# A change to a kernel

A Trainium2 kernel in raw Bass. Each change is traced through the code before it is run; then its result is given, and at the end why.

## The inputs

From the reference program:

~~~python
D_MODEL = 1024
BATCH = 1
SEQ = 2048
DEPTH = 2
N_MIXERS = 2
N_ATTN_LAYERS = (DEPTH + 1) // 2
N_REC_LAYERS = DEPTH // 2
HEAD_DIM = 64
N_HEADS = D_MODEL // HEAD_DIM
N_KV_HEADS = 2
GROUP = N_HEADS // N_KV_HEADS
ATTN_WIDTH = N_HEADS * HEAD_DIM
KV_WIDTH = N_KV_HEADS * HEAD_DIM
ATTN_IN = 2 * ATTN_WIDTH + 2 * KV_WIDTH
WINDOW = 128
ATTN_BLOCK = 128
ROPE_THETA = 500000.0
ROPE_DIM = HEAD_DIM // 4
REC_HEADS = 8
REC_KEY_DIM = 128
REC_VALUE_DIM = D_MODEL // REC_HEADS
FORGET_DIM = REC_HEADS * REC_KEY_DIM
REC_WIDTH = REC_HEADS * REC_VALUE_DIM
REC_IN = 2 * FORGET_DIM + 2 * REC_WIDTH
REC_CHUNK = 32
NORM_EPS = 1e-6
DEPTH_2 = 1
D_MIX = D_MODEL
GLA_HEADS = 4
GLA_DK = 64
GLA_DV = 128
GLA_KW = GLA_HEADS * GLA_DK
GLA_VW = GLA_HEADS * GLA_DV
GLA_GATE_RANK = 16
GLA_TAU = 16.0
GLA_CHUNK = 64
RWKV_HEAD = 64
RWKV_W = D_MIX - GLA_VW
RWKV_HEADS = RWKV_W // RWKV_HEAD
RWKV_DECAY_RANK = 64
RWKV_A_RANK = 64
RWKV_GN_EPS = 64e-5
GLA_IN = sum(GLA_SPLITS)
def setup_inputs(seed=0):
    out = dict(first_inputs(seed))
    for name, value in second_inputs(seed + 1).items():
        if name != "x":
            out[name + "_2"] = value
    return out
def setup_inputs(seed=0):
    import zlib
    import numpy as np
    out = dict(_drawn_inputs(seed))
    spreads = {}
    factors = {'attn_sinks': 5.612,
     'rec_gnorm_w': 3.957,
     'gla_gate_bias_2': 4.971,
     'gla_norm_w_2': 4.459,
     'rwkv_w_up_2': 4.257,
     'rwkv_a0_2': 6.77,
     'rwkv_k_k_2': 4.081,
     'rwkv_k_a_2': 3.382,
     'rwkv_ln_w_2': 4.76,
     'rwkv_ln_b_2': 22.312}
    for name, (base, spread) in spreads.items():
        noise = np.random.default_rng([zlib.crc32(name.encode()), seed]).standard_normal(out[name].shape)
        drawn = base * np.exp(spread * noise) if base else spread * noise
        out[name] = __import__('jax').numpy.asarray(drawn.astype(out[name].dtype))
    for name, factor in factors.items():
        out[name] = (out[name] * factor).astype(out[name].dtype)
    return out
~~~

## The kernel

This version passes the check below. Parts that the changes do not touch are left out, as marked.

~~~python
import itertools
from contextlib import ExitStack
import numpy as np
import concourse.bass as bass
from concourse import mybir
F32 = mybir.dt.float32
F32R = mybir.dt.float32r
I32 = mybir.dt.int32
I8 = mybir.dt.int8
ACT = mybir.ActivationFunctionType
ALU = mybir.AluOpType
AX = mybir.AxisListType
P = 128
T = 2048
D = 1024
NT = T // P
KC = D // P
G = 512
NG = T // G
# ... lines 20 to 58 left out
def constant_tables():
# ... lines 60 to 72 left out
    phases = {
        "common": {"ident": (s == t), "head_ones": (s // HD == t // HD), "ones": np.ones((P, P))},
        "attention": {"band": np.concatenate([np.where(t > s, 0.0, NEG), np.where(t <= s, 0.0, NEG)], 1),
                      "freq": np.tile(inv.astype(np.float32)[None, :], (P, NT))},
# ... lines 77 to 80 left out
    cols, spans, at, off = [], {}, {}, 0
    for phase, parts in phases.items():
        start, at[phase] = off, {}
        for name, a in parts.items():
# ... lines 85 to 87 left out
            cols.append(a)
# ... lines 89 to 95 left out
    return np.concatenate(cols, 1), spans, at, select
# ... lines 97 to 101 left out
class Steps:
    def __init__(self, sem, names, each):
        self.sem, self.names, self.each, self.n, self.base = sem, names, each, 0, 0
    def did(self, name):
        assert self.names[(self.n - self.base) % len(self.names)] == name, (name, self.names)
        self.n += 1
        return self.sem, self.each
    def by(self, name, unit=0):
        assert unit >= 0, (name, unit)
        return self.sem, self.each * (self.base + unit * len(self.names) + self.names.index(name) + 1)
    def end(self):
        return self.sem, self.each * self.n
class Banks:
    def __init__(self, aps):
        self.aps, self.order, self.place = aps, [], {}
    def take(self, *what):
        i = len(self.order)
        self.order.append(what)
        self.place[what] = self.aps[i % len(self.aps)]
        before = self.order[i - len(self.aps)] if i >= len(self.aps) else None
# ... lines 122 to 124 left out
def merge(*streams):
    live = [[gen, 0, count] for gen, count in streams if gen is not None]
    while live:
        s = min(live, key=lambda s: s[1] / s[2])
        if next(s[0], "end") == "end":
# ... lines 130 to 150 left out
class Core:
    def __init__(self, nc, ctx, ins, spans, at):
# ... lines 153 to 155 left out
        self.before, self.freed, self.ready, self.moved, self.last_store, self.banks_free, self.head = [], [], [], [], None, [], None
        self.bank = [ctx.enter_context(nc.psum_tensor(f"bank{i}", [P, 512], F32))[:, :] for i in range(8)]
# ... lines 158 to 160 left out
        self.hT, self.hT_cut = whole("hT"), self.second_name("hT_cut", KC * T, at_byte, KC)
        at_byte = nc.sbuf_base
        self.oT, self.oT_cut = whole("oT"), self.second_name("oT_cut", KC * T, at_byte, KC)
# ... lines 164 to 173 left out
    def second_name(self, name, words, at_byte, blocks):
        t = self.nc.alloc_sbuf_tensor_at(name, [P, words], F32R, offset=-(-at_byte // 32) * 32)
        return t[:, :].rearrange("p (c t) -> p c t", c=blocks)
# ... lines 177 to 182 left out
    def cols(self, name):
        o, w = COLUMNS[name]
        return self.columns[:, o:o + w]
# ... lines 186 to 195 left out
    def steps(self, name, *names, each=1):
# ... lines 197 to 200 left out
        if s not in self.every:
            self.every.append(s)
# ... lines 203 to 205 left out
    def phase(self, kept=()):
        self.before = [s.end() for s in self.every if s.n and s not in kept]
# ... lines 208 to 229 left out
def norm_steps(k):
    s = {"act": k.steps("norm_squares", "sq"), "dve": k.steps("norm_scale", "mean", "scaled"),
         "pool": k.steps("norm_root", "root"), "pe": k.steps("norm_turned", "t0", "t1"),
         "hT": k.steps("hT_written", "h0", "h1")}
# ... lines 234 to 236 left out
    b, before = banks.take(f"h{half}", tile)
# ... lines 238 to 243 left out
def keep_rows(k, S, banks, nw, tile, half):
    v = k.dve
    v.wait_ge(*S["pe"].by(f"t{half}", tile))
    v.tensor_tensor(k.hT[:, 4 * half:4 * half + 4, tile * P:(tile + 1) * P],
                    banks.at(f"h{half}", tile).rearrange("p (c t) -> p c t", c=4),
                    bc(nw[:, 4 * half:4 * half + 4], 2, P), ALU.mult).then_inc(*S["hT"].did(f"h{half}"))
def attention(k):
    k.phase()
    pe, a, v, pool, sp = k.pe, k.act, k.dve, k.pool, k.sp
    w_in = k.ins["attn_w_in"][0]
    x_in = k.ins["x"][0]
    WB, WN = 2 * P, 6
    blocks, of_rows = 9, 5
    PAIRS = blocks * KC // 2
    TICKS = NG * blocks * KC
    LEAD = 3
    U = 4 * NT
    cols = lambda g: slice(g * G, (g + 1) * G)
    rows_1 = k.room(KC * G).rearrange("p (c n) -> p c n", c=KC)
# ... lines 263 to 269 stand in the diff
    norm_room = [k.oT[:, :, cols(1)], k.hT[:, :, cols(2)], k.oT[:, :, cols(2)], k.hT[:, :, cols(1)]]
    room_of = lambda t: norm_room[t // 2 if t < 4 else 0 if t < 8 else t // 4]
    x_at = lambda t: room_of(t)[:, 2 * (t % 2):2 * (t % 2) + 2, :]
    h_at = lambda t: room_of(t)[:, 4 + 2 * (t % 2):6 + 2 * (t % 2), :]
    nw, st, zb, hb = k.room(KC), k.room(16), k.room(KC), k.room(KC)
    b_row, sinks = k.room(QKV), k.room(NH)
    cs, sn = k.room(NT * RH), k.room(NT * RH)
    pos_i = k.oT[:, 6, 3 * G:3 * G + NT].bitcast(I32)
    o, w = k.spans["attention"]
    k.tables["attention"] = k.room(w)
    band, freq = k.c("band", "attention"), k.c("freq", "attention")
    csv, snv = (x.rearrange("p (n f) -> p n f", f=RH) for x in (cs, sn))
# ... lines 282 to 286 left out
    th, ub = k.rooms(2, G), k.rooms(2, G)
    fb, banks = Banks(k.bank[0:4]), Banks(k.bank[4:8])
# ... lines 289 to 294 left out
    f_pe = k.steps("fill_products", "p")
    r_v = k.steps("qkv_rows", "a", "b")
    z_a, z_v = k.steps("z_tanh", "th"), k.steps("z_gated", "u", "o")
    l_v = k.steps("z_late", "m")
# ... lines 299 to 301 left out
    Qpe = k.steps("qkv_turned_products", "q0", "q1", "k")
# ... lines 303 to 307 left out
    d_v = k.steps("scores_divided", "sum", "rc", "p")
    t0_pe, t1_pe = k.steps("prob_turned_before", "t"), k.steps("prob_turned_own", "t")
    t0_a, t1_a = k.steps("probT_before", "t"), k.steps("probT_own", "t")
    o_pe, o_v = k.steps("values_products", "o"), k.steps("values_kept", "o")
    def taken(kind, n):
        at = {"h0": (N["hT"], "h0"), "h1": (N["hT"], "h1"), "q0": (Qa, "q0"), "q1": (Qa, "q1"), "k": (Qa, "k"),
              "s0": (s_v, "m0"), "s1": (s_v, "m1"), "t0": (t0_a, "t"), "t1": (t1_a, "t"), "o": (o_v, "o"),
              "ra": (r_v, "a"), "rb": (r_v, "b"), "z": (z_v, "u")}
        s, name = at[kind]
        return s.by(name, n - 4 if kind == "t0" else n)
    view = lambda u: (u // 4, u // 2 % 2, u % 2, P if u < 4 else 0)
# ... lines 319 to 325 stand in the diff
    ended = lambda m: f_pe.by("p", 4 * m + 3)
    kv_of = lambda t: kv_rows[t // 4 % 2][:, t % 4, :]
# ... lines 328 to 338 stand in the diff
        ahead[32 + 2 * c] = [("cut", 1, c)]
    beside = {}
    for g in (2, 3):
        for i in range(4):
# ... lines 343 to 349 stand in the diff
                does[name](*args)
        fill = does["fill"]()
        for name, *t in (("na", 0), ("na", 1), ("nb", 0), ("na", 2), ("nb", 1), ("na", 3), ("lead",), ("nb", 2), ("nb", 3)):
            do(name, *t)
        for c in range(KC):
            do("cut", 0, c)
        for n in range(64):
            next(fill)
            for event in ahead.get(n, ()):
                do(*event)
        went = 64
        for u in range(-2, U + 1):
# ... lines 362 to 382 left out
            if step == 2 and (u + 2) // 4 + 1 < NT:
                do("rope", (u + 2) // 4 + 1)
            if step == 3 and (u + 2) // 4 + 1 < NT:
                do("prep", (u + 2) // 4 + 1)
            for _ in range(left - 3):
                next(fill)
            for event in beside.get(u, ()):
                do(*event)
            if u == U - 1:
                run(fill)
    def on_sp():
        def load_x(t):
            if t >= 4:
# ... lines 396 to 402 stand in the diff
                "(c p) n -> p c n", p=P)).then_inc(*w_got[n % WN].did("in"))
        row = lambda out, src: sp.dma_start(out, src.unsqueeze(0).broadcast_to([P, src.shape[0]]))
        for t in range(4):
            load_x(t)
        for n in range(WN):
            load_w(n)
        sp.dma_start(pos_i, k.ins["positions"]).then_inc(*p_got.did("in"))
        sp.dma_start(k.tables["attention"], k.ins["table"][:, o:o + w]).then_inc(*t_got.did("in"))
        row(b_row, k.ins["attn_b_in"][0, 0:QKV]).then_inc(*b_got.did("in"))
        row(sinks, k.ins["attn_sinks"][0]).then_inc(*s_got.did("in"))
        for t in range(4, 6):
            load_x(t)
        tiles_behind = {12: (6,), 14: (7,), 41: (8, 9), 47: (10,), 51: (11,), 77: (12, 13), 83: (14,), 87: (15,)}
        for n in range(WN, NG * PAIRS):
# ... lines 417 to 419 left out
    def on_pe():
# ... lines 421 to 429 left out
        def fill():
            for m in range(NG * blocks):
                g, b = block_of(m)
                pair = []
                for name in names_of(m):
                    bank, before = fb.take(*name)
                    if before is not None:
                        pe.wait_ge(*taken(*before))
                    pair.append(bank)
                for c in range(KC):
                    n = 4 * m + c // 2
                    hi, lo = h_hi[g][:, c, :], k.hT_cut[:, c, cols(g)]
# ... lines 442 to 446 left out
                    if b < of_rows:
# ... lines 448 to 455 left out
                    if c % 2:
                        ins.then_inc(*f_pe.did("p"))
                    yield
        def prep(t):
            rows = q_rows[t // 4][:, 2 * (t % 4):2 * (t % 4) + 2, :]
            for half in range(2):
# ... lines 462 to 468 left out
                ins.then_inc(*Qpe.did(f"q{half}"))
# ... lines 470 to 475 left out
            ins.then_inc(*Qpe.did("k"))
        def scores(u):
# ... lines 478 to 481 left out
            for par in range(2):
# ... lines 483 to 485 left out
                pair.append(b)
# ... lines 487 to 503 left out
        def sums(u):
# ... lines 505 to 515 left out
            ins.then_inc(*o_pe.did("o"))
        in_turn(nb=nb, fill=fill, prep=prep, scores=scores, turn=turn, sums=sums)
    def on_act():
        def rounded(n):
            if n < NG * PAIRS:
# ... lines 521 to 527 left out
        def cut(g, c):
            if c == 0:
                a.wait_ge(*N["hT"].by("h1", 4 * g + 3))
                if g >= 2:
                    a.wait_ge(*ended(blocks * (g - 1) - 1))
            act(a, h_hi[g][:, c, :], k.hT[:, c, cols(g)], ACT.Copy).then_inc(*h_a.did("hi"))
        def tanh(m, i):
            g, b = block_of(m)
            if b < of_rows:
                return
            f = 2 * (b - of_rows) + i
# ... lines 539 to 542 left out
            if n >= 2:
                a.wait_ge(*z_v.by("o", n - 2))
# ... lines 545 to 548 left out
        def fill():
            for n in range(TICKS):
# ... lines 551 to 555 left out
            for i in range(2):
                tanh(NG * blocks - 1, i)
        def angles():
            for i, out in enumerate((sn, cs)):
                a.wait_ge(*rope_v.by(f"r4{i}"))
                act(a, out, k.oT[:, 7, 3 * NT * RH:4 * NT * RH], ACT.Sin).then_inc(*rope_a.did(("sin", "cos")[i]))
        def prep(t):
            for half in range(2):
                a.wait_ge(*Qpe.by(f"q{half}", t))
# ... lines 565 to 568 left out
            a.wait_ge(*Qpe.by("k", t))
# ... lines 570 to 580 left out
        def turn(u):
            for s in range(0 if u >= 4 else 1, 2):
# ... lines 583 to 586 left out
                if u >= 2 and s == (0 if u >= 4 else 1):
                    a.wait_ge(*o_pe.by("o", u - 2))
                act(a, probT4(u)[:, s], banks.at(f"t{s}", u).rearrange("p (h q) -> p h q", h=QUAD),
                    ACT.Copy).then_inc(*(t1_a if s else t0_a).did("t"))
        in_turn(na=na, lead=lead, cut=cut, fill=fill, angles=angles, prep=prep, scores=scores, turn=turn)
    def on_pool():
# ... lines 593 to 596 left out
        def rest(n):
            if n < NG * PAIRS:
# ... lines 599 to 605 left out
        def fill():
            for n in range(TICKS):
# ... lines 608 to 611 left out
    def on_dve():
        def angles():
            n = NT * RH
            pos, ang, turn, red = (k.oT[:, 7, i * n:(i + 1) * n] for i in range(4))
            v.wait_ge(*p_got.by("in"))
            v.tensor_copy(pos[:, 0:NT], pos_i).then_inc(*rope_v.did("pos"))
            v.wait_ge(*t_got.by("in"))
            v.wait_ge(*rope_v.by("pos"))
            v.tensor_tensor(ang.rearrange("p (n f) -> p n f", f=RH), freq.rearrange("p (n f) -> p n f", f=RH),
                            bc(pos[:, 0:NT], 2, RH), ALU.mult).then_inc(*rope_v.did("ang"))
# ... lines 622 to 647 left out
            ts(v, st[:, s0 + 1:s0 + 2], st[:, s0:s0 + 1], 1.0 / D, ALU.mult, EPS, ALU.add).then_inc(*N["dve"].did("mean"))
            v.wait_ge(*N["pool"].by("root", t))
            ts(v, h_at(t), x_at(t), st[:, s0 + 2:s0 + 3], ALU.mult).then_inc(*N["dve"].did("scaled"))
        def nb(t):
            for half in range(2):
                keep_rows(k, N, banks, nw, t, half)
        def cut(g, c):
            v.wait_ge(*h_a.by("hi", KC * g + c))
            v.tensor_tensor(k.hT_cut[:, c, cols(g)], k.hT[:, c, cols(g)], h_hi[g][:, c, :], ALU.subtract).then_inc(*h_v.did("lo"))
        def kept(m, i):
            g, b = block_of(m)
# ... lines 659 to 664 stand in the diff
                        v.wait_ge(*o_pe.by("o", 16 * (g - 1) + 3))
                    out = kv_rows[g % 2][:, 2 * i:2 * i + 2, :]
                else:
                    out = q_rows[g].rearrange("p (i c) (d n) -> p i c d n", i=4, d=2)[:, 2 * i:2 * i + 2, b // 2, b % 2, :]
                name, n = names_of(m)[i]
                v.tensor_tensor(out, fb.at(name, n).rearrange("p (i n) -> p i n", i=2),
                                bc(b_row[:, b * WB:(b + 1) * WB], 1, 2), ALU.add).then_inc(*r_v.did("ab"[i]))
# ... lines 672 to 682 stand in the diff
                    t0, t1 = waiting[f // 2][0], waiting[f // 2][-1] + 1
                    o2 = k.oT[:, f - 1:f + 1, t0 * P:t1 * P]
                    v.wait_ge(*z_v.by("o", n))
                    v.wait_ge(*o_v.by("o", 4 * (t1 - 1) + f // 2))
                    v.tensor_tensor(o2, o2, z_late[:, f - 1:f + 1, t0 * P - 3 * G:t1 * P - 3 * G], ALU.mult).then_inc(*l_v.did("m"))
        def fill():
            for n in range(TICKS):
                if n >= 8 and n % 8 in (1, 2):
                    kept(n // 8 - 1, n % 8 - 1)
                yield
            for i in range(2):
                kept(NG * blocks - 1, i)
        def rope(t):
            if t == 0:
                v.wait_ge(*rope_a.by("cos"))
            q = q_rows[t // 4][:, 2 * (t % 4):2 * (t % 4) + 2, :].rearrange("p c (h d) -> p c h d", d=HD)[:, :, :, 0:ROPE]
# ... lines 699 to 704 left out
            v.wait_ge(*r_v.by("b", of_rows * (t // 4) + of_rows - 1))
# ... lines 706 to 717 left out
            if t:
                v.wait_ge(*Qpe.by("k", t - 1))
# ... lines 720 to 722 left out
            mx, ng, rs, se, dn, rc = stats(u)
            lo = view(u)[3]
            v.wait_ge(*s_a.by("sink", u))
            v.tensor_tensor(dn, rs, se, ALU.add).then_inc(*d_v.did("sum"))
            v.wait_ge(*d_v.by("sum", u))
            v.reciprocal(rc, dn).then_inc(*d_v.did("rc"))
            v.wait_ge(*d_v.by("rc", u))
            for h in range(QUAD):
                d = ts(v, prob4(u)[:, h, lo:], prob4(u)[:, h, lo:], rc[:, h:h + 1], ALU.mult, 0.5, ALU.mult)
            d.then_inc(*d_v.did("p"))
        def values(u):
# ... lines 734 to 743 stand in the diff
                v.tensor_tensor(out, bank, z_late[:, blk:blk + 2, t * P - 3 * G:(t + 1) * P - 3 * G], ALU.mult).then_inc(*o_v.did("o"))
            else:
                waiting[blk // 2].append(t)
                v.wait_ge(*o_pe.by("o", u))
                v.tensor_copy(out, bank).then_inc(*o_v.did("o"))
        def scores(u):
            mx, ng, rs, se, dn, rc = stats(u)
            t, g, quad, lo = view(u)
            h0 = GRP * g + QUAD * quad
            if u == 0:
                v.wait_ge(*s_got.by("in"))
# ... lines 755 to 767 left out
            v.tensor_tensor(se, sinks[:, h0:h0 + QUAD], mx, ALU.subtract).then_inc(*s_v.did("se"))
        gated, waiting = set(), [[] for _ in range(4)]
        v.tensor_copy(nw, k.cols("pre0")).then_inc(*set_v.did("nw"))
        v.tensor_copy(zb, k.cols("att_zb")).then_inc(*set_v.did("zb"))
        v.wait_ge(*set_v.by("zb"))
        ts(v, hb, zb, 0.5, ALU.mult).then_inc(*set_v.did("hb"))
        v.wait_ge(*set_v.by("hb"))
        in_turn(na=na, nb=nb, cut=cut, fill=fill, angles=angles, rope=rope, divide=divide, values=values, scores=scores)
    k.settle(pe, a, v, pool, sp)
    on_sp()
    on_pe()
# ... lines 779 to 785 stand in the diff
    early, later = [c for c, _ in k.freed], [c for c in range(KC) if c not in freed]
    k.phase()
    pe, a, v, pool, sp = k.pe, k.act, k.dve, k.pool, k.sp
    pairs, pairs_cut = (x.rearrange("p (c s n) -> p c s n", c=KC, s=2) for x in k.room_cut(2 * KC * D))
    wo, wo_lo, wo_hi = pairs[:, :, 0], pairs_cut[:, :, 0], pairs_cut[:, :, 1]
    rows = [(name, k.room(D), src) for name, src in (("b", bias), ("p", post_w), ("l", last_w)) if src is not None]
    row = {name: at for name, at, _ in rows}
    nw = k.room(KC) if next_w is not None else None
    x_at, y_at, junk, st = k.rooms(2, D), k.rooms(2, D), k.room(D), k.room(16)
    part = lambda ap, t: ap[:, :, t * P:(t + 1) * P]
    banks = Banks(k.bank)
# ... lines 797 to 800 left out
    for s in stored:
        if s not in k.stores:
            k.stores.append(s)
    h_kept = [k.loads(f"h{g}_moved") for g in range(NG)] if h_out is not None else None
# ... lines 805 to 820 left out
    N = {"pe": k.steps("norm_turned", "t0", "t1"), "hT": k.steps("hT_written", "h0", "h1")}
    def taken(kind, n):
        if kind[0] == "m":
            return y_ok.by("y" + kind[1], n)
        return N["hT"].by(kind, n)
    def last_use(i):
        return taken(*[what for n, what in enumerate(banks.order) if n % len(k.bank) == i][-1])
    def in_turn(cut, first, rest, ahead=None):
        for t in range(NT):
            if t + 2 < NT:
                cut(t + 2)
# ... lines 832 to 836 left out
        rest(NT - 1)
    def nothing(t):
        pass
    def on_sp():
# ... lines 841 to 846 left out
        def rest(t):
# ... lines 848 to 850 left out
            elif t < NT - 1:
                store(t)
        def store(t):
            sp.wait_ge(*s_v.by("new", t))
            sp.dma_start(x_out[t * P:(t + 1) * P, :], x_at[t % 2]).then_inc(*stored[t % 2].did("in"))
            if h_out is not None and t % 4 == 3:
                g = t // 4
                sp.wait_ge(*N["hT"].by("h1", t))
                sp.dma_start(h_out[:, :, g * G:(g + 1) * G], k.hT[:, :, g * G:(g + 1) * G]).then_inc(*h_kept[g].did("in"))
        def last_store():
            store(NT - 1)
            return stored[(NT - 1) % 2].end()
        k.last_store = last_store
        for c in early + later:
            if c in freed:
                sp.wait_ge(*freed[c])
            elif c == later[0]:
# ... lines 868 to 872 left out
    def on_pe():
        def piece(t, c, n, b):
            return product(pe, b, (part(k.hT_cut, t)[:, c, :], part(k.oT_cut, t)[:, c, :]),
                           (wo_hi[:, c, n * 512:(n + 1) * 512], wo_lo[:, c, n * 512:(n + 1) * 512]),
                           start=(c == order[0]), stop=(c == order[-1]))
        def first(t):
            pe.wait_ge(*cut_by(t))
            if t == 0:
                pair = [banks.take(f"m{n}", t)[0] for n in range(2)]
                for c in order:
                    pe.wait_ge(*w_v.by("lo", order.index(c)))
                    for n in range(2):
                        ins = piece(t, c, n, pair[n])
                        if c == order[-1]:
                            ins.then_inc(*m_pe.did(f"m{n}"))
                return
            for n in range(2):
# ... lines 890 to 892 left out
                for c in order:
# ... lines 894 to 900 left out
        order = early + later
        k.settle(pe)
        in_turn(nothing, first, rest, ahead=lambda t: nxt.on_pe(t, last_use))
    def on_act():
        def cut(t):
            act(a, part(k.hT_cut, t), part(k.oT, t), ACT.Copy).then_inc(*c_a.did("hi"))
# ... lines 907 to 926 left out
        cut(0)
        for c in early[:2]:
            rounded(c)
        cut(1)
# ... lines 931 to 935 left out
        in_turn(cut, nothing, rest, ahead=lambda t: nxt.on_act(t))
    def on_pool():
        def cut(t):
            pool.wait_ge(*c_a.by("hi", t))
            pool.tensor_tensor(part(k.oT_cut, t), part(k.oT, t), part(k.hT_cut, t), ALU.subtract).then_inc(*c_p.did("lo"))
# ... lines 941 to 949 left out
        cut(1)
        k.settle(pool)
        in_turn(cut, nothing, rest, ahead=lambda t: nxt.on_pool(t))
    def on_dve():
# ... lines 954 to 988 left out
        v.tensor_tensor(part(k.oT_cut, 0), part(k.oT, 0), part(k.hT_cut, 0), ALU.subtract).then_inc(*c_v.did("lo"))
# ... lines 990 to 994 left out
        if next_w is not None:
            v.tensor_copy(nw, k.cols(next_w)).then_inc(*nw_ok.did("set"))
            v.wait_ge(*nw_ok.by("set"))
        v.wait_ge(*r_got.end())
        in_turn(nothing, nothing, rest, ahead=lambda t: nxt.on_dve(t))
    if head is not None:
        nxt = head(k, lambda t: m_pe.by("m1", t), lambda t: N["hT"].by("h1", t))
# ... lines 1002 to 1007 left out
    k.banks_free = [y_ok.end(), N["hT"].end()] if next_w is not None else []
    k.freed = [m_pe.end()]
    k.ready = [m_pe.end(), N["hT"].by("h1", 3)] if next_w is not None else []
    k.moved = [s.by("in") for s in h_kept] if h_out is not None else []
class RecurrenceHead:
    def __init__(self, k, products_of, rows_of):
        self.k, self.products_of, self.rows_of = k, products_of, rows_of
        self.order = ((1, "f"), (0, "q"))
        self.got = {i: k.loads(f"wr{i}_loaded") for i, _ in self.order}
        self.rounded = {i: k.steps(f"wr{i}_rounded", "hi") for i, _ in self.order}
        self.rest = {i: k.steps(f"wr{i}_rest", "lo") for i, _ in self.order}
# ... lines 1019 to 1022 left out
        self.raw = {i: column(k.oT, 2 * n) for n, (i, _) in enumerate(self.order)}
        self.lo = {i: column(k.oT_cut, 2 * n) for n, (i, _) in enumerate(self.order)}
        self.hi = {i: column(k.oT_cut, 2 * n + 1) for n, (i, _) in enumerate(self.order)}
        self.h_hi, self.h, self.h_lo = k.oT_cut[:, :, 2 * G:3 * G], k.hT[:, :, 0:G], k.hT_cut[:, :, 0:G]
    def on_sp(self, t):
        if t == 5:
            self.k.sp.wait_ge(*self.products_of(3))
            for i, _ in self.order:
                src = self.k.columns_of(self.k.ins["rec_w_in"][0], i * D, RK)
                self.k.sp.dma_start(self.raw[i], src).then_inc(*self.got[i].did("in"))
    def on_act(self, t):
        a = self.k.act
        if t in (7, 8):
            i = self.order[t - 7][0]
# ... lines 1037 to 1044 left out
    def on_pool(self, t):
        pool = self.k.pool
        if 8 <= t < 12:
            i = self.order[(t - 8) // 2][0]
# ... lines 1049 to 1060 left out
    def on_pe(self, t, last_use):
        pe = self.k.pe
        if t < NT - 1:
            return
        for n, (i, name) in enumerate(self.order):
            pe.wait_ge(*last_use(n))
            pe.wait_ge(*self.rest[i].by("lo"))
            for c in range(KC):
                if n == 0:
                    pe.wait_ge(*self.h_v.by("lo", c))
                ins = product(pe, self.k.bank[n], (self.hi[i][:, c, :], self.lo[i][:, c, :]),
                              (self.h_hi[:, c, :], self.h_lo[:, c, :]), start=(c == 0), stop=(c == KC - 1))
            ins.then_inc(*self.products.did(name))
def recurrence(k):
    freed, head, banks_free = k.freed, k.head, k.banks_free
    early = [i for i, _ in head.order]
# ... lines 1077 to 1091 left out
    sel, sel_at = k.room(width // 4).bitcast(I8), k.oT[:, 0:4, G:G + width // 4]
# ... lines 1093 to 1096 left out
    fb, kb = Banks(k.bank[0:4]), Banks(k.bank[4:8])
# ... lines 1098 to 1100 left out
    hi_of = lambda g: (k.oT_cut if g < NG // 2 else k.hT_cut)[:, :, ((g + NG // 2) % NG) * G:((g + NG // 2) % NG + 1) * G]
    cols = lambda g: slice(g * G, (g + 1) * G)
# ... lines 1103 to 1142 left out
    def on_sp():
# ... lines 1144 to 1148 left out
        for done in freed:
# ... lines 1150 to 1153 left out
        k.before.append(k.last_store())
# ... lines 1155 to 1160 left out
    def on_pe():
        def project(i, name, u):
# ... lines 1163 to 1169 left out
            for c in range(KC):
                if h == 0 and i == 1:
                    pe.wait_ge(*h_v.by("lo", g * KC + c))
                ins = product(pe, b, (hi[:, c, :], lo[:, c, :]), (hi_of(g)[:, c, :], k.hT_cut[:, c, cols(g)]),
# ... lines 1174 to 1277 left out
    def place_states():
        i = 0
        for u in range(UN):
            h, g = unit(u)
            for j in range(4):
                if j == 3 and g == NG // 2 - 1:
# ... lines 1284 to 1287 left out
    def old_state(u, j):
# ... lines 1289 to 1293 left out
        return kept[:, h * RK:(h + 1) * RK] if g == NG // 2 else places[u - 1, 3]
    def on_act():
# ... lines 1296 to 1298 left out
        def round_h(g, c, after=None):
            if after is not None:
                a.wait_ge(*Fpe.by("v", after))
            act(a, hi_of(g)[:, c, :], k.hT[:, c, cols(g)], ACT.Copy).then_inc(*h_a.did("hi"))
# ... lines 1303 to 1345 left out
        def back(u):
# ... lines 1347 to 1351 left out
            for l in range(LEVELS):
# ... lines 1353 to 1358 left out
                elif l + 2 == LEVELS:
# ... lines 1360 to 1386 left out
    def on_pool():
# ... lines 1388 to 1429 left out
        def back(u):
# ... lines 1431 to 1434 left out
            for l in range(LEVELS):
# ... lines 1436 to 1438 left out
                elif l + 2 == LEVELS:
# ... lines 1440 to 1452 left out
    def on_dve():
        def rest_h(g, c):
            v.wait_ge(*h_a.by("hi", g * KC + c))
            v.tensor_tensor(k.hT_cut[:, c, cols(g)], k.hT[:, c, cols(g)], hi_of(g)[:, c, :],
# ... lines 1457 to 1487 left out
        def back(u):
# ... lines 1489 to 1496 left out
            for l in range(LEVELS):
# ... lines 1498 to 1501 left out
                elif l + 2 == LEVELS:
# ... lines 1503 to 1535 left out
            stt(v, k.oT[:, h, cols(g)], e_of(u, 6), gn, z, ALU.mult, ALU.mult).then_inc(*Bv.did("out"))
# ... lines 1537 to 1541 left out
        v.tensor_copy(l0, k.cols("lb0")).then_inc(*set_v.did("lb0"))
        v.tensor_copy(l1, k.cols("lb1")).then_inc(*set_v.did("lb1"))
        v.tensor_copy(gn, k.cols("rec_gn")).then_inc(*set_v.did("gn"))
# ... lines 1545 to 1570 left out
    k.freed = [(i, Fpe.by(name, UN - 1)) for i, name in pieces]
    k.ready = [Fpe.by("v", UN - 2), Bv.by("out", UN // 2 - 1)]
def gla(k):
    freed = k.freed
# ... lines 1575 to 1577 left out
    fb, kb = Banks(k.bank[0:3]), Banks(k.bank[3:8])
# ... lines 1579 to 1600 left out
    units = [(g, p) for g in range(NG) for p in range(2)]
# ... lines 1602 to 1638 left out
    def in_turn(cut, front, gates, back):
        rounds = 10
        run(cut(0))
# ... lines 1642 to 1655 left out
    def on_sp():
# ... lines 1657 to 1668 left out
        for done in freed:
# ... lines 1670 to 1686 left out
    def on_pe():
        k.settle(pe)
        def bank(kind, u):
# ... lines 1690 to 1698 left out
        def lows(g):
            b = bank("low", g)
            if g == 0:
                pe.wait_ge(*g_got.by("in"))
            for c in range(KC):
                r = slice(32 * (c % 4), 32 * (c % 4) + 32)
                ins = pe.matmul(b[r, :], wg[:, c, :], k.hT[:, c, cols_of(g)], start=(c < 4), stop=(c >= 4))
            ins.then_inc(*l_pe.did("low"))
        def block(kind, u):
            g, p = units[u]
            n = index(kind, u)
            b = bank(kind, u)
            pe.wait_ge(*w_p.by("lo", n))
            for c in range(KC):
# ... lines 1713 to 1716 left out
                elif kind == "z1":
                    ins.then_inc(*Fpe.did(f"z1_{c}"))
                yield
        def gates(u):
            g, p = units[u]
            if p == 1 and g + 1 < NG:
# ... lines 1723 to 1725 left out
        def front(u):
            g, p = units[u]
            b = bank("g", u)
# ... lines 1729 to 1734 left out
            for n in range(2):
                b = bank(f"v{n}", u)
# ... lines 1737 to 1804 left out
    def on_act():
# ... lines 1806 to 1825 left out
        def round_h(g, c):
            if g in (1, 2):
                a.wait_ge(*Fpe.by("z1" if c == KC - 1 else f"z1_{c}", 2 * g - 1))
            act(a, hi_of(g, c), k.hT[:, c, cols_of(g)], ACT.Copy).then_inc(*h_a.did("hi"))
        def cut(g):
# ... lines 1831 to 1876 left out
        def gates(u):
            g, p = units[u]
            turns = p == 1 and g + 1 < NG
# ... lines 1880 to 1914 left out
        run(cut(0))
        low_kept(0)
        a.wait_ge(*set_v.by("st"))
        in_turn(lambda g: cut(g) if g else nothing(), front, gates, back)
# ... lines 1919 to 1958 left out
    def on_dve():
# ... lines 1960 to 1962 left out
        def rest_h(g, c):
            v.wait_ge(*h_a.by("hi", g * KC + c))
            v.tensor_tensor(lo_of(g, c), k.hT[:, c, cols_of(g)], hi_of(g, c), ALU.subtract).then_inc(*h_v.did("lo"))
        def cut(g):
# ... lines 1967 to 2002 left out
        def gates(u):
            g, p = units[u]
            def gated(h):
                v.wait_ge(*Fa.by(f"th{h}", u))
                stt(v, k.oT[:, 2 * p + h, cols_of(g)], tz, 1.0, fb.at(f"z{h}", u), ALU.add, ALU.mult).then_inc(*Fv.did(f"z{h}"))
            yield from ticks(8)
            gated(0)
            if p == 1 and g + 1 < NG:
                yield from cut(g + 1)
# ... lines 2012 to 2014 left out
        def back(u):
# ... lines 2016 to 2035 left out
            for h in range(2):
# ... lines 2037 to 2041 left out
                stt(v, k.oT[:, 2 * p + h, cols_of(g)], n_at[h], gn, k.oT[:, 2 * p + h, cols_of(g)], ALU.mult, ALU.mult).then_inc(*Bv.did(f"out{h}"))
# ... lines 2043 to 2045 left out
        run(cut(0))
        v.tensor_copy(bias, k.cols("gla_b")).then_inc(*set_v.did("bias"))
        v.tensor_copy(gn, k.cols("gla_gn")).then_inc(*set_v.did("gn"))
# ... lines 2049 to 2056 left out
        in_turn(lambda g: cut(g) if g else nothing(), front, gates, back)
# ... lines 2058 to 2062 left out
    k.freed = [(c, Fpe.by("v1", UN - 1)) for c in range(2)] + [
        (2 + (BN - 4 + i) % 3, Fpe.by(kinds[i], UN - 1)) for i in (1, 2, 3)]
    k.ready = [Fpe.by("z1", UN - 1), Bv.by("out1", 1)]
def delta_rule(k, h_saved):
    freed, ready, moved = k.freed, k.ready, k.moved
    k.phase()
    nc, pe, a, v, pool, sp = k.nc, k.pe, k.act, k.dve, k.pool, k.sp
    fb, cb, sb = Banks(k.bank[0:2]), Banks(k.bank[2:4]), Banks(k.bank[4:8])
    w_in = k.ins["w_in_2"][0]
    spare = k.oT[:, 0:4, :].rearrange("p c t -> p (c t)")
# ... lines 2073 to 2083 left out
    wa, up, cols = room(G), room(512), room(80)
# ... lines 2085 to 2087 left out
    col = lambda name, i: cols[:, names[name] + i:names[name] + i + 1]
# ... lines 2089 to 2104 left out
    groups = [(g, p) for g in range(NG) for p in range(4)]
# ... lines 2106 to 2122 left out
    blocks = [("w", g, None) if p is None else (kind, g, p) for g in range(NG)
              for p, kind in [(None, "w")] + [(p, kind) for p in range(4) for kind in "krvz"]]
    index = {what: n for n, what in enumerate(blocks)}
# ... lines 2126 to 2130 left out
    h_got = [k.loads(f"h{g}_moved") for g in range(NG)]
    w_a, w_p = k.steps("wd_rounded", "hi"), k.steps("wd_rest", "lo")
    h_a, h_v = k.steps("h_rounded", "hi"), k.steps("h_rest", "lo")
    set_v = k.steps("delta_columns", "cols", "nm", "half", "kh", "k1", "left", *(f"kept{i}" for i in range(4)))
    g_pe, g_a, g_v = k.steps("gates_products", "w"), k.steps("gates_scalar", "0", "1", "2", "tanh"), k.steps("gates_vector", "w")
    Fpe = k.steps("d_front_products", "k", "w0", "a0", "r", "ss", "v", "z_0", "z_1", "bn", *(f"z_{c}" for c in range(2, KC - 1)), "z")
    Fa = k.steps("d_front_scalar", "k0", "k1", "k2", "w0", "a0", "gl", "kat", "av", "sq", "r0", "r1", "r2", "ln", "rs",
                 "al", "eb", "en", "end", "v0", "v1", "v2", "z")
# ... lines 2139 to 2159 left out
    def in_turn(cut, solve, scores, carry, front):
        rounds = 10
        run(cut(0))
# ... lines 2163 to 2191 left out
    def on_sp():
        for done in freed:
            sp.wait_ge(*done)
        for n, (kind, g, p) in enumerate(blocks):
            if n >= 3:
                sp.wait_ge(*block_done(blocks[n - 3]))
            sp.dma_start(raw[n % 3], k.columns_of(w_in, first_col[kind] + (p or 0) * P, P)).then_inc(*w_got[n % 3].did("in"))
            if n == 2:
                k.before.append(k.last_store())
# ... lines 2201 to 2205 left out
        for g in range(NG):
            sp.wait_ge(*moved[g])
            sp.dma_start(k.hT[:, :, cols_of(g)], h_saved[:, :, cols_of(g)]).then_inc(*h_got[g].did("in"))
    def on_pe():
        mm = pe.matmul
        k.settle(pe)
        def bank(from_ring, kind, n):
# ... lines 2213 to 2216 left out
        def block(kind, g, p, steps, mid={}):
            n = index[kind, g, p]
            b = bank(fb, kind, g if p is None else 4 * g + p)
            pe.wait_ge(*w_p.by("lo", n))
            for c in range(KC):
# ... lines 2222 to 2229 left out
                elif kind == "z":
                    ins.then_inc(*steps.did(f"z_{c}"))
                yield
        def front(i):
            u = i // 2
            g, p = groups[u]
            def gates():
# ... lines 2237 to 2241 left out
                b = [bank(sb, "w0", u), bank(cb, "a0", u)]
# ... lines 2243 to 2249 left out
            def squares():
                b = bank(cb, "ss", u)
                pe.wait_ge(*Fa.by("sq", u))
                mm(b, k.c("head_ones"), sq, start=True, stop=True).then_inc(*Fpe.did("ss"))
            def bonus():
                b = bank(cb, "bn", u)
# ... lines 2256 to 2269 left out
        def halve(l, s, ring, steps, came, t1, vec):
            b = bank(ring, f"l{l}a", s)
# ... lines 2272 to 2279 left out
            x4 = bank(ring, f"l{l}X", s)[:, 0:SW].rearrange("p (h j t) -> p h j t", h=2, j=2) if l < 5 else None
            z4 = bank(ring, f"l{l}Z", s)[:, 0:SW].rearrange("p (h j t) -> p h j t", h=2, j=2)
# ... lines 2282 to 2293 left out
        def scores(s):
# ... lines 2295 to 2297 left out
            for i, pair in enumerate(((alpha, beta), (kappa, vf_at[u % 2]))):
                b = bank(sb, f"tr{i}", s)
# ... lines 2300 to 2304 left out
            b2 = [bank(sb, f"m{h}", s).rearrange("p (i j n) -> p i j n", i=2, j=2) for h in range(2)]
# ... lines 2306 to 2312 left out
            b2 = [bank(sb, f"x{h}", s)[:, 0:SW].rearrange("p (m j t) -> p m j t", m=2, j=2) for h in range(2)]
# ... lines 2314 to 2324 left out
        def solve(s):
            tm, m, wu = tm5(s), m5(s), wu4
            b4 = bank(sb, "lk", s)[:, 0:SW].rearrange("p (j h t) -> p j h t", j=2, h=2)
# ... lines 2328 to 2336 left out
            b4 = bank(sb, "wu", s).rearrange("p (j h n) -> p j h n", j=2, h=2)
# ... lines 2338 to 2346 left out
            b2 = [bank(sb, f"gu{c}", s)[:, 0:SW].rearrange("p (j m t) -> p j m t", j=2, m=2) for c in range(2)]
# ... lines 2348 to 2358 left out
            b2 = [bank(sb, f"ry{c}", s)[:, 0:SW].rearrange("p (m j t) -> p m j t", m=2, j=2) for c in range(2)]
# ... lines 2360 to 2368 left out
        def carry(s):
            b = bank(cb, "c", s)
# ... lines 2371 to 2381 left out
            b = bank(cb, "y", s)
# ... lines 2383 to 2389 left out
            b = bank(cb, "mean", s)
# ... lines 2391 to 2393 left out
            b = bank(cb, "var", s)
# ... lines 2395 to 2398 left out
    def on_act():
        def split(n):
            if n < len(blocks):
                a.wait_ge(*w_got[n % 3].by("in", n // 3))
                if n >= 3:
                    a.wait_ge(*block_done(blocks[n - 3]))
# ... lines 2405 to 2413 left out
        def round_h(g, c):
# ... lines 2415 to 2418 left out
            act(a, hi_of(g, c), k.hT[:, c, cols_of(g)], ACT.Copy).then_inc(*h_a.did("hi"))
        def cut(g):
# ... lines 2421 to 2431 left out
        def front(i):
# ... lines 2433 to 2446 left out
            def decays():
# ... lines 2448 to 2456 left out
                act(a, ends[u % 4], eb.rearrange("p (n t) -> p n t", t=CH)[:, :, CH - 1], ACT.Copy).then_inc(*Fa.did("end"))
# ... lines 2458 to 2482 left out
            else:
                yield from block("v", g, p, {2: roots, 5: decays})
                keep("v")
                turn = p == 3 and g + 1 < NG
# ... lines 2487 to 2528 left out
        run(cut(0))
# ... lines 2530 to 2532 left out
    def on_pool():
        def split(n):
            if n < len(blocks):
# ... lines 2536 to 2573 left out
    def on_dve():
        def rest_h(g, c):
# ... lines 2576 to 2578 left out
            v.tensor_tensor(lo_of(g, c), k.hT[:, c, cols_of(g)], hi_of(g, c), ALU.subtract).then_inc(*h_v.did("lo"))
        def cut(g):
# ... lines 2581 to 2590 left out
        def front(i):
# ... lines 2592 to 2645 left out
            else:
# ... lines 2647 to 2649 left out
                yield from block({1: steps_in, 5: bonus}, g + 1 if p == 3 and g + 1 < NG else None)
                v.wait_ge(*Fa.by("z", u))
                stt(v, k.oT[:, 4 + p, cols_of(g)], tz, 1.0, fb.at("z", u), ALU.add, ALU.mult).then_inc(*Fv.did("z"))
# ... lines 2653 to 2703 left out
        def carry(s):
# ... lines 2705 to 2725 left out
            stt(v, k.oT[:, 4 + p, tok], y_at, 0.5, k.oT[:, 4 + p, tok], ALU.mult, ALU.mult).then_inc(*Cv.did("out"))
# ... lines 2727 to 2729 left out
        run(cut(0))
        k.settle(v)
        v.tensor_copy(cols[:, 0:off], k.columns[:, o0:o0 + off]).then_inc(*set_v.did("cols"))
        v.wait_ge(*set_v.by("cols"))
        ts(v, cols[:, off:off + 13], cols[:, 0:13], -1.0, ALU.mult, 1.0, ALU.add).then_inc(*set_v.did("nm"))
        ts(v, cols[:, names["w0"]:names["w0"] + 8], cols[:, names["w0"]:names["w0"] + 8], 0.5, ALU.mult).then_inc(*set_v.did("half"))
        ka = cols[:, names["ka"]:names["ka"] + 4]
        ts(v, cols[:, names["kh"]:names["kh"] + 4], ka, 0.5, ALU.mult).then_inc(*set_v.did("kh"))
        ts(v, cols[:, names["k1"]:names["k1"] + 4], ka, -0.5, ALU.mult, 1.0, ALU.add).then_inc(*set_v.did("k1"))
# ... lines 2739 to 2749 left out
    k.freed = [Fpe.by("z", UN - 1)]
def build(nc, ins, out, x1, x2, h2, spans, at):
    with ExitStack() as ctx:
# ... lines 2753 to 2763 left out
        for s in k.stores:
            k.sp.wait_ge(*s.end())
# ... lines 2766 to 2770 left out
def kernel(**inputs):
# ... lines 2772 to 2780 left out
    positions = np.ascontiguousarray(np.asarray(inputs["positions"]).reshape(NT, P).T)
# ... lines 2782 to 2792 left out
~~~

## The check

Each version is built for the chip and then run in the instruction-level simulator with its race detector on. The run must end, and the outputs must be finite and agree with the reference within bounds. A version can fail by a data race, a semaphore race, a deadlock, NaN or inf, wrong values, a read of memory that it has not written, or a refusal by the build. The simulator fills memory that was never written with NaN and refuses most reads of bytes that still belong to an earlier tile. The race detector takes semaphore waits and drains, with what follows from them, as order. Queue order serves between TensorE's matmuls and transposes, except in the row-tile case below; on another engine it does not order a compute instruction's write after an earlier compute instruction's read, whatever the distance. It also counts as data races, when nothing orders them, two engines on one PSUM bank and 32-partition quadrant, reads included; two matmuls from different row tiles of one tiling mode into one bank and quadrant; and two Pool instructions in which different Q7 cores both read or both write the same 16 partitions, the cores being counted from each operand's start partition. A wait on an engine's compute instruction covers its earlier compute instructions. Most reads of SBUF or PSUM bytes last written under another tensor's name are refused, padding included.

## Change 1, to the kernel above

~~~diff
--- before.py
+++ after.py
@@ -263,7 +263,7 @@
     w_at = [k.room_cut(2 * 2 * WB) for _ in range(WN)]
     raw = [x[0].rearrange("p (s c n) -> p s c n", s=2, c=2)[:, 0] for x in w_at]
     w_lo, w_hi = ([x[1].rearrange("p (s c n) -> p s c n", s=2, c=2)[:, s] for x in w_at] for s in range(2))
-    q_rows = [k.hT[:, :, cols(3)], rows_1, k.oT[:, :, cols(3)], k.hT[:, :, cols(0)]]
+    q_rows = [k.hT[:, :, cols(3)], rows_1, k.oT[:, :, cols(3)], rows_1]
     kv_rows = [k.room(4 * WB).rearrange("p (i n) -> p i n", i=4) for _ in range(2)]
     h_hi = [k.oT_cut[:, :, cols(2)], k.oT_cut[:, :, cols(3)], k.hT_cut[:, :, cols(0)], k.hT_cut[:, :, cols(1)]]
     z_late = k.hT[:, :, cols(2)]
@@ -319,7 +319,9 @@
     prob4 = lambda u: prob[u % 2].rearrange("p (h w) -> p h w", h=QUAD)
     probT4 = lambda u: probT[u % 2].rearrange("p (s h q) -> p s h q", s=2, h=QUAD)
     stats = lambda u: [stat[u % 3][:, i * QUAD:(i + 1) * QUAD] for i in range(6)]
-    block_of = lambda m: (m // blocks, m % blocks)
+    last_z = [(g, b) for g in (2, 3) for b in range(of_rows, blocks)]
+    order = [(g, b) for g in range(NG) for b in range(blocks) if (g, b) not in last_z] + last_z
+    block_of = lambda m: order[m]
     names_of = lambda m: ([("ra", block_of(m)[0] * of_rows + block_of(m)[1]), ("rb", block_of(m)[0] * of_rows + block_of(m)[1])]
                           if block_of(m)[1] < of_rows else
                           [("z", block_of(m)[0] * KC + 2 * (block_of(m)[1] - of_rows) + i) for i in range(2)])
@@ -328,11 +330,11 @@
     def due(u):
         if u < 0:
             return 64 + 4 * (u + 3)
-        if u < 32:
-            return 72 + (u + 1) * 9 // 2
-        if u < 43:
-            return 216 + (u - 31) * 40 // 11
-        return min(TICKS, 256 + (u - 42) * 32 // 19)
+        if u < 28:
+            return 72 + 4 * (u + 1)
+        if u < 44:
+            return 184 + (u - 27) * 40 // 16
+        return min(TICKS, 224 + (u - 43) * 64 // 20)
     ahead = {8: [("na", 4)], 11: [("na", 5), ("nb", 4)], 14: [("nb", 5)], 17: [("na", 6)], 20: [("na", 7), ("nb", 6)],
              23: [("nb", 7)], 26: [("angles",)], 50: [("rope", 0)], 54: [("prep", 0)]}
     for c in range(KC):
@@ -343,7 +345,7 @@
             beside.setdefault(16 * (g - 2) + 2 + 2 * i, []).append(("na", 4 * g + i))
             beside.setdefault(16 * (g - 2) + 3 + 2 * i, []).append(("nb", 4 * g + i))
         for c in range(KC):
-            beside.setdefault(16 * (g - 2) + 11 + c // 2, []).append(("cut", g, c))
+            beside.setdefault(16 * (g - 2) + (11 if g == 2 else 9) + c // 2, []).append(("cut", g, c))
     def in_turn(**does):
         def do(name, *args):
             if name in does:
@@ -396,7 +398,7 @@
                 sp.wait_ge(*N["dve"].by("scaled", t - 2))
             sp.dma_start(x_at(t), x_in[t * P:(t + 1) * P, :].rearrange("p (c n) -> p c n", c=2)).then_inc(*x_got[t % 4].did("in"))
         def load_w(n):
-            g, b, j = n // PAIRS, n % PAIRS // 4, n % 4
+            b, j = block_of(n // 4)[1], n % 4
             if n >= WN:
                 sp.wait_ge(*f_pe.by("p", n - WN))
             sp.dma_start(raw[n % WN], w_in[2 * j * P:(2 * j + 2) * P, b * WB:(b + 1) * WB].rearrange(
@@ -659,6 +661,8 @@
             if b < of_rows:
                 if m == 0 and i == 0:
                     v.wait_ge(*b_got.by("in"))
+                if g == NG - 1 and b == 0 and i == 0:
+                    v.wait_ge(*Qpe.by("k", 7))
                 v.wait_ge(*ended(m))
                 if b == of_rows - 1:
                     if g >= 2 and i == 0:
@@ -672,11 +676,15 @@
                 return
             f = 2 * (b - of_rows) + i
             n = g * KC + f
-            out = z_late[:, f, :] if g == NG - 1 else k.oT[:, f, cols(g)]
+            out = z_late[:, f, :] if g == NG - 1 else ub[n % 2] if g == 2 else k.oT[:, f, cols(g)]
             v.wait_ge(*z_a.by("th", n))
             ts(v, ub[n % 2], fb.at("z", n), zb[:, f:f + 1], ALU.add).then_inc(*z_v.did("u"))
             v.wait_ge(*z_v.by("u", n))
             stt(v, out, th[n % 2], 1.0, ub[n % 2], ALU.add, ALU.mult).then_inc(*z_v.did("o"))
+            if g == 2:
+                v.wait_ge(*z_v.by("o", n))
+                v.wait_ge(*o_v.by("o", 4 * (4 * g + 3) + f // 2))
+                v.tensor_tensor(k.oT[:, f, cols(g)], k.oT[:, f, cols(g)], ub[n % 2], ALU.mult).then_inc(*l_v.did("m"))
             if g == NG - 1 and i == 1:
                 gated.add(f // 2)
                 if waiting[f // 2]:
@@ -734,10 +742,13 @@
             t, g, quad, _ = view(u)
             blk = 4 * g + 2 * quad
             out, bank = k.oT[:, blk:blk + 2, t * P:(t + 1) * P], banks.at("o", u)[:, 0:2 * P].rearrange("p (j q) -> p j q", j=2)
-            if t // 4 < NG - 1:
+            if t // 4 < 2:
                 v.wait_ge(*z_v.by("o", KC * (t // 4) + blk + 1))
                 v.wait_ge(*o_pe.by("o", u))
                 v.tensor_tensor(out, bank, out, ALU.mult).then_inc(*o_v.did("o"))
+            elif t // 4 == 2:
+                v.wait_ge(*o_pe.by("o", u))
+                v.tensor_copy(out, bank).then_inc(*o_v.did("o"))
             elif blk // 2 in gated:
                 v.wait_ge(*z_v.by("o", KC * (NG - 1) + blk + 1))
                 v.wait_ge(*o_pe.by("o", u))
@@ -779,7 +790,7 @@
     on_act()
     on_pool()
     on_dve()
-    k.freed = [(c, Qpe.by("k", 7)) for c in range(2)] + [(c, f_pe.end()) for c in range(2, 5)]
+    k.freed = [(c, Qpe.by("k", NT - 1)) for c in range(2)] + [(c, f_pe.end()) for c in range(2, 5)]
     k.ready = [Qpe.by("k", NT - 1), o_v.by("o", 7)]
 def finish_layer(k, x_in, x_out, w_out, bias, post_w, next_w, last_w, h_out=None, head=None):
     freed, ready = dict(k.freed), k.ready
~~~

### Trace

1. Hunks, in order.
- `q_rows[3]` moves from `k.hT[:, :, cols(0)]` to `rows_1`, the buffer of `q_rows[1]`.
- `block_of` becomes a table that moves the z blocks of groups 2 and 3 to the end.
- `due(u)` gets new fill targets.
- The cuts of group 3 start at round 25 instead of 27.
- `load_w` takes `b` from `block_of`.
- `kept` gains a wait on `Qpe` "k" 7.
- z of group 2 goes to `ub`, then multiplies `k.oT` in place and signals `l_v`.
- `values` copies for tiles 8 to 11.
- `k.freed` for c 0 and 1 waits on `NT - 1`.

2. The order table. Groups 0 and 1 keep m 0..17. Group 2 rows are m 18..22, group 3 rows 23..27, z of group 2 is 28..31, z of group 3 is 32..35. Row index `g * of_rows + b` still rises 0..19 and z index `g * KC + f` still rises 0..31, so the counts behind `r_v`, `z_a` and `z_v` stay in step. `load_w` uses `n // 4` = m, which agrees with the `c // 2` pairs of the PE's `n = 4 * m + c // 2`.

3. Sharing `rows_1`. Does group 3 overwrite rows of tiles 4..7 that PE still turns? The first write is m=23, i=0, which now waits `Qpe.by("k", 7)`. Group 1's last PE transposes come before that increment, and they follow the DVE rope that they waited on. Later blocks 24..27 come behind the same wait. The wait sits at DVE tick 8·24+1 = 193, while `prep(7)` is issued in a round no later than 25, whose target is 176. PE therefore issues it well before it needs anything from m=23. That closes both the race and the cycle question here.

4. z of group 2. `stt` writes `out` = `ub[n % 2]`, its own second input, element for element. Then `v.wait_ge(*z_v.by("o", n))` orders the read of `ub`, and `o_v` at 44 + f//2 orders the read of `k.oT`. The next write of that `ub` is n+2; between them DVE waits `z_v` "u" n+1, an instruction issued after the multiply, so the multiply is covered. `tanh` for n+2 waits "o" n, which frees `th`.

5. Can that `o_v` wait block its own engine? m=28, i=0 runs at n=233, i.e. on the 234th `next`. Targets: due(46) = 224+9 = 233, due(47) = 224+12 = 236. So it falls in round 47 and needs values of unit 44. f=2 (n=241) needs unit 45, and f=6 (n=257) needs 47. The calls of `values` are in left-out lines, but the margin is about two rounds at f=0 and grows. No fault shows here.

6. z of group 3. `z_late` is `k.hT[:, :, cols(2)]`, the bytes of group 2's low halves, read up to m=31. The first write is m=32 behind `th`, which follows the products of m=32, hence all of m=31. `values` for tile ≥ 12 keeps its gated and waiting branches.

7. Group 3's cuts. `nb(15)` falls at 16+3+6 = 25 and `("cut", 3, 0)` at 25. The list for round 25 has `nb` appended first, so DVE issues its writes of `hT` before its own part of the cut, and ACT's cut waits for `N["hT"]` "h1" 15. The ACT wait `ended(17)` concerns tick 144, which is below due(25) = 176. PE reaches tick 184 in round 28, when chunks 0..5 have been issued and 6 and 7 follow in that same round; PE only waits. This is closed.

8. The new `due` against `rope`. DVE's `rope(t)` contains `v.wait_ge(*r_v.by("b", of_rows * (t // 4) + of_rows - 1))`, a wait on DVE's own increments. Those come from `kept`, called inside DVE's `fill` at n = 8(m+1)+1+i. Is the producing `kept` always issued before the waiting `rope`?

9. Which round holds `rope(8)`? It needs `(u + 2) // 4 + 1 == 8`, so u is 26..29. `rope` has step 2 and `prep` step 3 of the same four rounds, so `rope(8)` comes at 28 or earlier. The passing code helps to place it: `rope(12)` needs "b" 19, formerly m=31, i=1, n=258, the 259th `next`. Old due(42)=256, due(43)=257, due(44)=256+3=259. Only round 44 reaches 259, which puts `rope` at `(u + 2) % 4 == 2`, with up to three ticks of the round before it (`range(left - 3)` takes the remainder afterwards).

10. The same count for the new schedule.
- `rope(4)`, round 12: needs 115, due(11)=120. Satisfied.
- `rope(12)`, round 44: m=27, i=1, n=226, needs 227; due(43)=224, due(44)=224+64//20=227. Exactly met if the three ticks come first.
- `rope(8)`, round 28: needs "b" 14, m=22, i=1, n=8·23+2=186, the 187th `next`. due(27)=72+112=184 and due(28)=184+40//16=186. At most 186 calls are made by the end of round 28.

So n=185 (i=0) has run, but `kept(22, 1)` at n=186 has not. Under the old formula due(27) was 72+126=198, so the wait was long satisfied.

11. Could something else supply it? `r_v` "b" is incremented only in `kept`, on DVE. `rope(8)` precedes the tick in DVE's own instruction stream, so the engine waits for an increment that stands behind the wait. A fixed three ticks per round regardless of `left` would supply it. But the old tail from 256 at round 42 had 32 ticks for some 20 rounds; a plain `next(fill)` three times a round would have run past the end of the generator. The round's first ticks (within lines 362 to 382) are left out, so slack of one tick there cannot be excluded outright.

12. The last hunk. `Qpe.by("k", NT - 1)` covers the last reads of `rows_1`, now also tiles 12..15. This is consistent.

13. Weighing. The data moves are guarded: the riskiest reuse, `rows_1`, is closed by the `Qpe` wait, and the `ub` reuse by the `z_v` waits. The fault that stands is the schedule. `rope(8)` is placed one fill tick ahead of the `kept` that releases its own wait, on the same in-order engine. DVE would stop there, PE and ACT behind it, on every schedule. The forecast is a deadlock, with doubt only over the unseen tick accounting.

Verdict before the run: it deadlocks (chance of passing: 27 in 100).

### Result

The version deadlocked.

~~~text
DeadlockException: Deadlock detected!
simulate(): machine quiescent with 40 timeline(s) still parked — deadlock:
  core 0 I-302: parked on SemWait { wait: SyncWait { sync_type: semaphore, id: 126, ant_name: Some("fill_products"), wait_mode: sem_ge_imm, wait_value: Some(95), wait_reg: None }, receive_overhead_ns: 0 }
  core 0 I-3410: parked on SemWait { wait: SyncWait { sync_type: semaphore, id: 135, ant_name: Some("qkv_rotated"), wait_mode: sem_ge_imm, wait_value: Some(26), wait_reg: None }, receive_overhead_ns: 12 }
  core 0 I-5939: parked on SemWait { wait: SyncWait { sync_type: semaphore, id: 138, ant_name: Some("scores_max"), wait_mode: sem_ge_imm, wait_value: Some(127), wait_reg: None }, receive_overhead_ns: 8 }
  core 0 I-6868: parked on SemWait { wait: SyncWait { sync_type: semaphore, id: 122, ant_name: Some("wa_rounded"), wait_mode: sem_ge_imm, wait_value: Some(97), wait_reg: None }, receive_overhead_ns: 35 }
[cut]
~~~

## Trying a fix

Step 10 names it: `rope(8)` stands before `kept(22, 1)`. "qkv_rotated" 26 is likely PE's `prep(8)`; "scores_max" 127, "wa_rounded" 97 and "fill_products" 95 likely follow. DVE's entry is cut. `due(27)` must reach 187; `rope(12)` similarly wants `due(43)` 227, relying on no unseen tick placement.

~~~diff
--- before.py
+++ after.py
@@ -332,8 +332,8 @@
             return 64 + 4 * (u + 3)
         if u < 28:
-            return 72 + 4 * (u + 1)
+            return 72 + (u + 1) * 33 // 8
         if u < 44:
-            return 184 + (u - 27) * 40 // 16
-        return min(TICKS, 224 + (u - 43) * 64 // 20)
+            return 187 + (u - 27) * 40 // 16
+        return min(TICKS, 227 + (u - 43) * 61 // 20)
     ahead = {8: [("na", 4)], 11: [("na", 5), ("nb", 4)], 14: [("nb", 5)], 17: [("na", 6)], 20: [("na", 7), ("nb", 6)],
              23: [("nb", 7)], 26: [("angles",)], 50: [("rope", 0)], 54: [("prep", 0)]}
~~~

Now `due(27)` is 187 and `due(43)` is 227, so the last `kept` of each row group precedes its `rope` by a round, and `due(63)` stays 288. Tick 233 moves to round 46; it needs `values(44)`, likely issued in round 45. Ticks 184 to 188 use chunks cut by round 27. The main doubt is a race or ordering fault in the later, so far unreached z blocks of group 2. Chance of passing: 77 in 100.

The patched version passed the check.

The pass confirms that the deadlock is gone and that no further fault shows in the z blocks; the patched version was not run on a chip. The patch cures the order and gives up only some of the change's tick targets. "must reach 187" is too strong: the 187th call may also come in round 28, ahead of `rope(8)`. The rise of `due(43)` was not tested alone, and `values(44)` in round 45 is a guess at left-out lines.

## Why change 1 failed

One engine issues its waits and the instructions that carry its increments in order, and an unmet wait holds what stands behind it, so an increment that stands behind the wait for it in the same stream cannot release it. The Trainium skill's PSUM page gives VectorE a strict FIFO queue. Before the change the old formula protected the unchanged wait with due(27) = 198. A chip would hang too, by the Trainium skill's hang guide, which names unsatisfiable semaphore waits as a cause.

The trace in hindsight. Steps 8 to 10 decided it, and their counts hold.

Step 9's placing of `rope(8)` at "28 or earlier" and step 11's doubt over "slack of one tick" rested on left-out lines. The patched version issues the needed tick in round 27, so it does not depend on the count of ticks inside round 28; it does need `rope(8)` to come after that tick, and its end shows that it does. Step 9's "Only round 44 reaches 259" is too strong: by the old formula due(45) is 261, and round 45 falls out only because `prep` has to follow `rope` within the same four rounds. It leaves open whether the "Exactly met" of step 10 for `rope(12)` would have sufficed, because it raises due(43) to 227. Step 5's two-round margin rested on left-out calls of `values`; the patched version moves tick 233 a round earlier, to 46, and still ends.

To carry over. When a hand-written schedule of fill ticks per round is re-paced, count for every same-engine wait which tick issues its increment and whether that tick is issued before the wait; check each such tile, not only the last.
